# A change to a kernel

A Trainium2 kernel in raw Bass. Each change is traced through the code before it is run; then its result is given, and at the end why.

## The inputs

From the reference program:

~~~python
D_MODEL = 1024
BATCH = 1
SEQ = 2048
DEPTH = 1
DEC_BATCH = 8
DEC_SEQ = 16
PAST_LEN = 1024
CHUNK = 64
D_MIX = D_MODEL
D_A = D_MIX // 2
A_GROUPS = 4
A_GROUP_DIM = D_A // A_GROUPS
GMLP_CHUNK = 128
D_B = D_MIX - D_A
B_HEADS = 8
B_HEAD_DIM = D_B // B_HEADS
CONV_WIDTH = 4
LRU_C = 8.0
N_GROUPS = 4
EXPERTS_PER_GROUP = 8
N_EXPERTS = N_GROUPS * EXPERTS_PER_GROUP
TOP_K_INNER = 2
D_EXPERT = D_MODEL // 2
MOE_BLOCK = 128
EPS = 1e-6
kernel_name = "hymba_gmlp_rglru_hier_moe_stream_step"
~~~

The reference program's inputs, by name, type and shape:

~~~text
x_prompt: float32 [1, 2048, 1024]
x_sample: float32 [8, 16, 1024]
state_conv: float32 [1, 8, 3, 512]
state_rglru: float32 [1, 8, 512]
norm1_g: float32 [1, 1024]
w_in: float32 [1, 1024, 2048]
gmlp_ln_g: float32 [1, 512]
gmlp_ln_b: float32 [1, 512]
gmlp_w_s: float32 [1, 4, 128, 128]
gmlp_b_s: float32 [1, 4, 128]
conv_w: float32 [1, 4, 512]
conv_b: float32 [1, 512]
lru_w_a: float32 [1, 8, 64, 64]
lru_b_a: float32 [1, 8, 64]
lru_w_x: float32 [1, 8, 64, 64]
lru_b_x: float32 [1, 8, 64]
lru_lambda: float32 [1, 512]
w_out: float32 [1, 1024, 1024]
norm2_g: float32 [1, 1024]
router_group_w: float32 [1, 1024, 4]
router_group_b: float32 [1, 4]
router_expert_w: float32 [1, 1024, 32]
router_expert_b: float32 [1, 32]
expert_w_gate: float32 [1, 32, 1024, 512]
expert_w_up: float32 [1, 32, 1024, 512]
expert_w_down: float32 [1, 32, 512, 1024]
final_norm_g: float32 [1024]
~~~

## The kernel

This version passes the check below. Parts that the changes do not touch are left out, as marked.

~~~python
from contextlib import ExitStack
import concourse.bass as bass
from concourse import mybir
ALU = mybir.AluOpType
ACT = mybir.ActivationFunctionType
AX = mybir.AxisListType
F32 = mybir.dt.float32
U32 = mybir.dt.uint32
I32 = mybir.dt.int32
BF16 = mybir.dt.bfloat16
P = 128
D = 1024
KD = D // P
DA = 512
NC = DA // P
GT = 2
G = GT * P
SEQ = 2048
NPG = SEQ // G
STREAMS, FRAMES = 8, 16
NTOK = SEQ + STREAMS * FRAMES
NTILE = NTOK // P
TAPS = 4
NG, EPG = 4, 8
NE = NG * EPG
DE = 512
KE = DE // P
SIZES = (180, 156, 140, 132, 128)
CH = SIZES[0]
R1 = CH - P
RT = 64
CPE = -(-NTOK // CH)
SLOTS = CPE * CH
TMIN = 66
NW = NE + 1
EPS = 1e-6
GELU_C = 0.7978845608028654
BANKS = 8
BANK = 512
N_PAD = 96
RG = 4
LH = P // 2
DW = D + 16
FAR = 65536
class PsumJobs:
    def __init__(self, segments, begins):
        self.first, self.per, self.where = {}, {}, {}
        done = [0] * BANKS
        for name, times, jobs in segments:
            per = [0] * BANKS
            fresh = 0
            for job in jobs:
# ... lines 53 to 56 left out
                per[b] += 1
            self.first[name], self.per[name] = [d - begins.get(name, 0) * p for d, p in zip(done, per)], per
            done = [d + times * p for d, p in zip(done, per)]
    def bank(self, seg, job):
        return self.where[seg, job][0]
    def before(self, seg, it, job):
        b, u = self.where[seg, job]
        return it * self.per[seg][b] + (self.first[seg][b] + u)
def group_jobs(tiles, prev, ahead, plain=False):
    jobs = []
    for t in range(2):
        jobs += [f"xb{t}"] + ([f"lp{t - 1}"] if 0 < t <= prev else [])
        jobs += [f"h2T{t}a", f"h2T{t}b"] if t < prev else []
    jobs += (["lg0"] if prev else []) + ["v0"] + (["lp1"] if prev > 1 else [])
    jobs += [f"v{t}" for t in range(1, tiles)] + (["lg1"] if prev > 1 else [])
    jobs += [f"ga{c}" for c in range(NC)] + ["gg0", "gg1"] + (["pf"] if prev else [])
    jobs += [f"s{t}" for t in range(tiles)] + ["u0", "u1"]
    jobs += [f"xT{j}" for j in range(4)] if ahead else []
    return jobs + (["p2", "p4", "p1", "p5", "p6", "p3", "p7@p2"] if not plain
                   else [f"o{t}{h}" for t in range(tiles) for h in range(2)])
PAIRS = range(KD // 2)
JOBS = PsumJobs([
    ("start", 1, ["gb0", "gb1"] + [f"xT{j}" for j in range(4)]),
    ("first", 1, group_jobs(GT, 0, GT, True)),
    ("loop", NPG - 2, group_jobs(GT, GT, GT)),
    ("final", 1, group_jobs(GT, GT, 1)),
# ... lines 83 to 88 left out
def squares(g, what, t):
    if what == "in":
        if isinstance(g, int) and g == 0:
            return t
        return (g - 1) * 2 * GT + GT + t
    if isinstance(g, int) and g >= NPG - 1:
        return (NPG - 1) * 2 * GT + GT + 1 + (g - NPG + 1) * GT + t
    return g * 2 * GT + 2 * GT + t
def hymba_step(nc, a):
    with ExitStack() as ctx:
        def sb(name, shape, dt=F32):
            return ctx.enter_context(nc.sbuf_tensor(name, shape, dt))
        def sem(name):
            return ctx.enter_context(nc.semaphore(name))
        acc = nc.dram_tensor("acc_rows", [NTOK, DW], F32).ap()
        mixed = nc.dram_tensor("w_mixed", [3, P, 4 * BANK], F32).ap()
        h2_rows = nc.dram_tensor("h2_rows", [NTOK, D], F32).ap()
        table = nc.dram_tensor("slot_table", [NE * SLOTS + CH, 2], U32).ap()
# ... lines 107 to 141 left out
        before = sb("before", [P, P], BF16)
# ... lines 143 to 227 left out
        ps = [ctx.enter_context(nc.psum_tensor(f"ps{b}", [P, BANK], F32)) for b in range(BANKS)]
# ... lines 229 to 287 left out
        w_loaded = [[sem(f"w_loaded{i}{x}") for x in ("gu", "d")] for i in range(2)]
        ix_loaded = sem("ix_loaded")
        xg_loaded = sem("xg_loaded")
        sg_ready = sem("sg_ready")
        nx_loaded = sem("nx_loaded")
# ... lines 293 to 312 left out
        def wait(eng, s, value):
            if not (isinstance(value, int) and value <= 0):
                eng.wait_ge(s, value)
        def wait_full(eng, seg, it, job):
            eng.wait_ge(psum_full[JOBS.bank(seg, job)], JOBS.before(seg, it, job) + 1)
            return ps[JOBS.bank(seg, job)]
        def wait_free(eng, seg, it, job):
            wait(eng, psum_read[JOBS.bank(seg, job)], JOBS.before(seg, it, job))
            return ps[JOBS.bank(seg, job)]
        def wait_out(eng, seg, it, job):
            eng.wait_ge(psum_read[JOBS.bank(seg, job)], JOBS.before(seg, it, job) + 1)
        def full(seg, job):
            return psum_full[JOBS.bank(seg, job)]
        def read(seg, job):
            return psum_read[JOBS.bank(seg, job)]
        pads = iter(range(N_PAD))
        def carry(eng):
            n = next(pads)
            return eng.tensor_tensor(pad[:, n:n + 1], mhalf[:, 0:1], mhalf[:, 0:1], ALU.mult)
        N_CONST = 12
        def size_ends(eng):
            return [0] + [eng.value_load(plan[0:1, 2 * P + k:2 * P + k + 1], min_val=2 * k + 4, max_val=P - 2)
                          for k in range(len(SIZES))]
        def rest_width(size):
            return RT // 2 if size - P <= RT // 2 else RT
        block = ctx.enter_context(nc.Block())
        @block.sync
        def _(sp):
            def load_x(g, t, dst, s):
                sp.dma_start(dst[:, t], a["x"].rearrange("(n p) d -> n p d", p=P)[bass.ds(g * GT + t, 1)]
                             .rearrange("a p d -> p (a d)")).then_inc(s[t], 16)
# ... lines 344 to 347 left out
            def load_w(lo, n, s):
                sp.dma_start(w_in_v[:, :, lo:lo + n], win[:, :, lo:lo + n]).then_inc(s, 16)
# ... lines 350 to 398 left out
            def quarter(i, j):
                return a["w_out"].rearrange("(k p) n -> p k n", p=P)[:, 4 * i:4 * i + 4, j * BANK:(j + 1) * BANK]
            def load_q(s, src):
                sp.dma_start(w_q[s], src).then_inc(wo_loaded[s], 16)
            def load_mixed(s, i):
                sp.dma_start(w_flat[s], mixed[i]).then_inc(wo_loaded[s], 16)
            for s, (i, j) in ((3, (0, 0)), (2, (0, 1)), (1, (1, 0)), (0, (1, 1))):
                load_q(s, quarter(i, j))
            def keep_mixed():
                sp.wait_ge(mix_ready, 2)
                sp.dma_start(mixed[1], w_flat[2]).then_inc(wo_loaded[2], 16)
                sp.wait_ge(mix_ready, 4)
                sp.dma_start(mixed[0], w_flat[0]).then_inc(wo_loaded[0], 16)
                sp.dma_start(mixed[2], w_flat[1]).then_inc(wo_loaded[1], 16)
                sp.wait_ge(wo_loaded[2], 32)
                load_q(2, quarter(0, 0))
                sp.wait_ge(wo_loaded[0], 32)
                load_q(0, quarter(1, 0))
            def rows(dst, g, t):
                n = g * GT + t
                return dst[0:NTOK].rearrange("(n p) d -> n p d", p=P)[bass.ds(n, 1)].rearrange("a p d -> p (a d)")
            def group(seg, it, g, nxt, tiles):
                for t in range(nxt):
                    if t == 0:
                        wait_full(sp, seg, it, "xT3")
                    load_x(g + 2, t, xa, xa_loaded)
                def store_x1(t, job):
                    wait_out(sp, seg, it, job)
                    sp.dma_start(rows(acc, g, t)[:, 0:D], xr[:, t]).then_inc(acc_stored[t], 16)
                if seg in ("loop", "final"):
                    wait_full(sp, seg, it, "p2")
                    load_mixed(0, 0)
                    wait_full(sp, seg, it, "p4")
                    load_q(1, quarter(1, 1))
                    wait_full(sp, seg, it, "p1")
                    load_mixed(2, 1)
                    if seg == "final":
                        wait_full(sp, seg, it, "p5")
                        load_q(3, quarter(0, 1))
                    wait_full(sp, seg, it, "p6")
                    load_q(0, quarter(1, 0))
                    if seg != "final":
                        wait_full(sp, seg, it, "p3")
                        load_mixed(1, 2)
                    store_x1(0, "p3")
                    wait_full(sp, seg, it, "p7")
                    load_q(2, quarter(0, 0))
                    store_x1(1, "p7")
                else:
                    for t in range(tiles):
                        store_x1(t, f"o{t}1")
                for t in range(tiles):
                    sp.wait_ge(h2_ready[t], g + 1)
                    sp.dma_start(rows(h2_rows, g, t), h2[:, t]).then_inc(h2_stored[t], 16)
            def next_xr(seg, it, g, tiles):
                for t in range(tiles):
                    sp.wait_ge(h2_stored[t], 16 * g)
                    sp.wait_ge(acc_stored[t], 16 * g)
                    load_x(g, t, xr, xr_loaded)
            group("first", 0, 0, GT, GT)
            sp.dma_start(g2c[:], a["norm2_g"].rearrange("a (k p) -> p k a", p=P), allow_slow_non_contiguous=True).then_inc(g2c_loaded, 16)
            keep_mixed()
# ... lines 461 to 466 left out
            group("final", 0, NPG - 1, 0, GT)
            sp.wait_ge(halo_ready, 1 + NPG)
            sp.dma_start(a["conv_p"], xbT[:, :, 0:TAPS - 1]).then_inc(state_out, 16)
            sp.wait_ge(h_ready, NPG)
            sp.dma_start(a["h_p"], hlast[:]).then_inc(state_out, 16)
            next_xr("last", 0, NPG, 1)
            sp.wait_ge(vn_ready, GT * NPG + 1)
            sp.dma_start(a["v_s"], vn[:, 0]).then_inc(state_out, 16)
            wait_out(sp, "last", 0, "xb1")
            for c in range(NC):
                sp.dma_start(a["conv_s"][:, c], xbs[:, c, :, FRAMES:FRAMES + TAPS - 1]).then_inc(state_out, 16)
            sp.wait_ge(h_ready, NPG + 1)
            sp.dma_start(a["h_s"], h0s[:]).then_inc(state_out, 16)
            wait_full(sp, "last", 0, "u1")
            def gate_up(e, i):
                for dst, src in ((wg_e[i], a["w_gate"]), (wu_e[i], a["w_up"])):
                    sp.dma_start(dst, src.rearrange("e (k p) f -> e p k f", p=P)[bass.ds(e, 1)]
                                 .rearrange("a p k f -> p (a k) f")).then_inc(w_loaded[i][0], 16)
            def down(e, i):
                sp.dma_start(wd_e[i], a["w_down"].rearrange("e (f p) d -> e p f d", p=P)[bass.ds(e, 1)]
                             .rearrange("a p f d -> p (a f) d")).then_inc(w_loaded[i][1], 16)
            gate_up(0, 0)
            group("last", 0, NPG, 0, 1)
            down(0, 0)
            sp.wait_ge(xn_ready, GT * NPG + 1)
            sp.dma_start(g1b[:], a["final_g"].broadcast_to([P, D])).then_inc(fg_loaded, 16)
            sp.wait_ge(acc_stored[0], 16 * (NPG + 1))
            sp.wait_ge(h2_stored[0], 16 * (NPG + 1))
            wait_out(sp, "early", 0, "plan")
            chunks = sp.value_load(plan[0:1, 2 * P + len(SIZES) - 1:2 * P + len(SIZES)], min_val=2 * len(SIZES) + 2, max_val=P - 2)
            def expert(q):
                return sp.value_load(plan[0:1, bass.ds(q, 1)], min_val=0, max_val=NE - 1)
            e = expert(1)
            gate_up(e, 1)
            down(e, 1)
            e = expert(2)
            wait_full(sp, "early", 0, "lgu")
            gate_up(e, 0)
            wait_full(sp, "early", 0, "rs")
            down(e, 0)
            e = expert(3)
            wait_full(sp, "chunk", 1, f"gu{KE - 1}")
            gate_up(e, 1)
            wait_full(sp, "chunk", 1, "rs")
            down(e, 1)
            with sp.Fori(4, chunks, 2) as q:
                for i in range(2):
                    e = expert(q + i)
                    wait_full(sp, "chunk", q + i - 2, f"gu{KE - 1}")
                    gate_up(e, i)
                    wait_full(sp, "chunk", q + i - 2, "rs")
                    down(e, i)
            sp.wait_ge(state_out, 16 * (NC + 4))
            for t in range(GT):
                n = NPG + (t == 0)
                sp.wait_ge(acc_stored[t], 16 * n)
                sp.wait_ge(h2_stored[t], 16 * n)
        @block.gpsimd
        def _(pool):
            def made(ins, s=const_pool):
                ins.then_inc(s, 1)
# ... lines 528 to 549 left out
            def root(col, n):
                pool.wait_ge(sq_ready, n + 1)
                carry(pool)
                nc.gpsimd.tensor_scalar(rstd[:, col:col + 1], ssq[:, col:col + 1], 1.0 / D, EPS, ALU.mult,
                                        ALU.add).then_inc(rs_link, 1)
                pool.wait_ge(rs_link, n + 1)
                nc.gpsimd.tensor_tensor(rstd[:, col:col + 1], rstd[:, col:col + 1], mhalf[:, 0:1],
                                        ALU.pow).then_inc(rs_ready, 1)
# ... lines 558 to 574 left out
            def scatter(n, t):
                pool.wait_ge(slot_ready, n + 1)
                carry(pool)
                for k in range(2):
                    pool.indirect_dma_start(table, bass.IndirectOffsetOnAxis(ap=slot[:, t, k:k + 1], axis=0),
                                            pay[:, t, k, :], None).then_inc(scattered, 16)
            def mix():
                wait_full(pool, "first", 0, "o11")
                nc.gpsimd.tensor_tensor(w_flat[3], w_flat[2], w_flat[3], ALU.subtract).then_inc(mix_ready, 1)
                nc.gpsimd.tensor_tensor(w_flat[2], w_flat[0], w_flat[2], ALU.subtract).then_inc(mix_ready, 1)
                pool.wait_ge(mix_ready, 1)
                nc.gpsimd.tensor_tensor(w_flat[0], w_flat[0], w_flat[3], ALU.subtract).then_inc(mix_ready, 1)
                pool.wait_ge(mix_ready, 3)
                nc.gpsimd.tensor_tensor(w_flat[1], w_flat[1], w_flat[0], ALU.subtract).then_inc(mix_ready, 1)
            def gather(h, tokens=NTOK):
                n = half_rows[h]
                pool.indirect_dma_start(xg[0:n, h, :], None, h2_rows[0:tokens],
                                        bass.IndirectOffsetOnAxis(ap=idx_in[0:n, h, 0:1], axis=0),
                                        bounds_check=tokens - 1, oob_is_err=False).then_inc(xg_loaded, 16)
            def early_index():
                pool.wait_ge(scattered, 16 * 2 * GT * NPG)
                pool.dma_start(idx_in[:, 0, :], table[0:P]).then_inc(ix_loaded, 16)
            def early_rows():
                for t in range(GT):
                    pool.wait_ge(h2_stored[t], 16 * NPG)
                pool.wait_ge(q_ready, NPG + 1)
                pool.wait_ge(ix_loaded, 16)
                gather(0, SEQ)
            def group(g, tiles, prev, ahead):
                for t in range(tiles):
                    pool.wait_ge(var_ready, g * GT + t + 1)
                    carry(pool)
                    nc.gpsimd.tensor_scalar(vrs[:, t], vmv[:, t, :, 1], EPS, None, ALU.add).then_inc(vrs_link, 1)
                    pool.wait_ge(vrs_link, g * GT + t + 1)
                    nc.gpsimd.tensor_tensor(vrs[:, t], vrs[:, t], mhalf[:], ALU.pow).then_inc(vrs_ready, 1)
                for t in range(ahead):
                    root(t, squares(g + 1, "in", t))
                for t in range(prev):
                    scatter((g - 1) * GT + t, t)
                if ahead == 0:
                    early_index()
                for t in range(tiles):
                    root(GT + t, squares(g, "x1", t))
                if ahead == 0:
                    early_rows()
                if prev:
                    pool.wait_ge(scattered, 16 * 2 * GT * g)
                    pool.nop().then_inc(pay_free, 1)
# ... lines 623 to 631 left out
            def load_index_at(row, dst, s):
                pool.dma_start(dst[:, 0, :], table[bass.ds(row, P)]).then_inc(s, 16)
                pool.dma_start(dst[0:R1, 1, :], table[P:][bass.ds(row, R1)]).then_inc(s, 16)
            pool.dma_start(idx_in[0:R1, 1, :], table[P:CH]).then_inc(ix_loaded, 16)
            load_index_at(0, idx_nx, nx_loaded)
            for t in range(GT):
                pool.wait_ge(h2_stored[t], 16 * (NPG + (t == 0)))
                pool.wait_ge(acc_stored[t], 16 * (NPG + (t == 0)))
            wait_full(pool, "last", 0, "o01")
            pool.wait_ge(ix_loaded, 32)
            gather(1)
            wait_out(pool, "early", 0, "plan")
            chunks = pool.value_load(plan[0:1, 2 * P + len(SIZES) - 1:2 * P + len(SIZES)], min_val=2 * len(SIZES) + 2, max_val=P - 2)
            final_q = pool.value_load(plan[0:1, 2 * P + len(SIZES):2 * P + len(SIZES) + 1], min_val=2 * len(SIZES) + 1, max_val=P - 3)
            def load_index(q, dst, s):
                row = pool.value_load(plan[0:1, bass.ds(q + P, 1)], min_val=0, max_val=NE * SLOTS)
                load_index_at(row, dst, s)
            def carried(n):
                pool.wait_ge(moe_carry, n)
                carry(pool).then_inc(moe_carry, 1)
            def gather_rows():
                for h in range(2):
                    gather(h)
            pool.wait_ge(xg_loaded, 32)
            load_index(1, idx_in, ix_loaded)
            pool.wait_ge(ix_loaded, 64)
            wait_full(pool, "early", 0, "p3")
            wait_full(pool, "early", 0, "l1")
            gather_rows()
            load_index_at(0, idx_y, y_stored)
            pool.nop().then_inc(yrs_ready, 1)
            pool.nop().then_inc(moe_carry, 5)
            def fetch_rows():
                for h, n in enumerate(half_rows):
                    pool.indirect_dma_start(part[0:n, h, :], None, acc,
                                            bass.IndirectOffsetOnAxis(ap=idx_out[0:n, h, 0:1], axis=0),
                                            bounds_check=NTOK - 1, oob_is_err=False).then_inc(part_loaded, 16)
            def roots(n, halves=half_rows):
                pool.wait_ge(ysq_ready, 2 * n + 1 + len(halves))
                carried(7 * n + 3)
                nc.gpsimd.tensor_scalar(rstd[:, 0:2], ssq[:, 0:2], 1.0 / D, EPS, ALU.mult,
                                        ALU.add).then_inc(yms_ready, 1)
                pool.wait_ge(yms_ready, n)
                nc.gpsimd.tensor_tensor(rstd[:, 0:2], rstd[:, 0:2], mhalf[:, 0:2], ALU.pow).then_inc(yrs_ready, 1)
            def store_rows(n, c, done, halves=half_rows):
                pool.wait_ge(iy_ready, n)
                pool.wait_ge(yfin_ready, done)
                carried(c)
                for h, r in enumerate(halves):
                    pool.indirect_dma_start(a["y"], bass.IndirectOffsetOnAxis(ap=idx_y[0:r, h, 0:1], axis=0),
                                            yfin[h], None,
                                            bounds_check=NTOK - 1, oob_is_err=False).then_inc(y_stored, 16)
            def row_numbers(n):
                nc.gpsimd.tensor_copy(tok2[:, :, 0:1], idx_out[:, :, 0:1]).then_inc(tok_link, 1)
                pool.wait_ge(tok_link, n + 1)
                nc.gpsimd.tensor_tensor(tok2[:, :, 1:2], tok2[:, :, 0:1], far[:], ALU.add).then_inc(tok_ready, 1)
            def next_rows(q, c):
                pool.wait_ge(nx_loaded, 32 * q + 32)
                carried(c)
                nc.gpsimd.tensor_copy(idx_out[:], idx_nx[:]).then_inc(io_ready, 1)
                pool.wait_ge(io_ready, q + 1)
                carried(c + 1)
                fetch_rows()
                row_numbers(q)
            def more_rows(q, seg, c):
                pool.wait_ge(ix_loaded, 32 * q + 96)
                wait_full(pool, seg, q, "xT3")
                carried(c)
                gather_rows()
                load_index(q + 1, idx_nx, nx_loaded)
            def finish(q, more):
# ... lines 703 to 709 left out
                if more:
                    pool.wait_ge(xg_loaded, 32 * q + 64)
                    load_index(q + 2, idx_in, ix_loaded)
                roots(q)
                pool.wait_ge(part_stored, 32 * q)
# ... lines 715 to 720 left out
            pool.wait_ge(marks_ready, 3)
            pool.wait_ge(xg_loaded, 64)
            load_index(2, idx_in, ix_loaded)
            next_rows(0, 5)
            more_rows(0, "early", 7)
# ... lines 726 to 731 left out
            store_rows(chunks, 7 * chunks + 4, 2 * final_q + 1, half_rows[0:1])
            pool.wait_ge(xg_loaded, 32 * chunks + 32)
            pool.wait_ge(nx_loaded, 32 * chunks)
            pool.wait_ge(part_stored, 32 * final_q)
            pool.wait_ge(y_stored, 32 * chunks + 16)
        @block.tensor
        def _(pe):
            def inputs(seg, it, tiles, have):
                n = tiles * P
                pe.wait_ge(xn_ready, have)
                for j in range(4):
                    bank = wait_free(pe, seg, it, f"xT{j}")
                    for kk in range(2):
                        for t in range(tiles):
                            mm = pe.transpose(bank[:, kk * n + t * P:kk * n + (t + 1) * P],
                                              xa[:, t, (2 * j + kk) * P:(2 * j + kk + 1) * P], ident[:])
                    mm.then_inc(full(seg, f"xT{j}"), 1)
            def group(seg, it, g, tiles, prev, ahead):
                n = tiles * P
                def channels(kind, lo, p):
                    bank = wait_free(pe, seg, it, f"{kind}{p}")
                    for cc in range(2):
                        col = lo + (2 * p + cc) * P
                        for k in range(KD):
                            mm = pe.matmul(bank[:, cc * n:(cc + 1) * n], w_in_v[:, k, col:col + P], hT[:, k, 0:n],
                                           start=(k == 0), stop=(k == KD - 1))
                    mm.then_inc(full(seg, f"{kind}{p}"), 1)
                def first_use(s, count):
                    if seg == "first":
                        pe.wait_ge(s, count)
                first_use(xb_loaded, 16)
# ... lines 763 to 774 left out
                for t in range(tiles):
                    bank = wait_free(pe, seg, it, f"v{t}")
                    for k in range(KD):
                        if t == 1 and prev > 1 and k == 0:
                            halves(seg, it, 1)
                        if t == 1 and prev > 1 and k == 4:
                            fold_halves(seg, it, 1)
                        mm = pe.matmul(bank[:, :], hT[:, k, t * P:(t + 1) * P], w_in_v[:, k, DA:2 * DA],
                                       start=(k == 0), stop=(k == KD - 1))
                    mm.then_inc(full(seg, f"v{t}"), 1)
                if prev > 1 and tiles == 1:
                    halves(seg, it, 1)
                first_use(const_dma, 16 * N_CONST)
                for p in range(2):
                    banks = [wait_free(pe, seg, it, f"ga{2 * p + h}") for h in range(2)]
                    for cc in range(2):
                        c = 2 * p + cc
                        pe.wait_ge(xc_ready, NC * g + c + 1)
                        for h in range(2):
# ... lines 794 to 796 left out
                            if cc:
                                mm.then_inc(full(seg, f"ga{2 * p + h}"), 1)
                    if prev > 1 and tiles == 1 and p == 0:
                        fold_halves(seg, it, 1)
                first_use(w1_loaded[3], 16)
# ... lines 802 to 815 left out
                for p in range(2):
                    channels("u", 0, p)
                if ahead:
                    inputs(seg, it, ahead, (g + 1) * GT + ahead)
                if seg in ("loop", "final"):
                    products(seg, it, g)
                else:
                    where, counts = (((3, 2), (1, 0)), (1, 1, 1, 1)) if seg == "first" else \
                        (((2, 3), (0, 1)), (2 * NPG + 1, 2 * NPG - 1, 2 * NPG + 1, 2))
                    wait_out(pe, seg, it, "u1")
                    for x, count in enumerate(counts):
                        pe.wait_ge(wo_loaded[x], 16 * count)
                    for t in range(tiles):
                        for i in range(2):
                            if i:
                                pe.wait_ge(cat_ready, g + 1)
                            for h in range(2):
                                bank = wait_free(pe, seg, it, f"o{t}{h}")
                                for k in range(4):
                                    mm = pe.matmul(bank[:, :], catT[:, 4 * i + k, t * P:(t + 1) * P],
                                                   w_q[where[i][h]][:, k, :], start=(i == 0 and k == 0),
                                                   stop=(i == 1 and k == 3))
                                if i:
                                    mm.then_inc(full(seg, f"o{t}{h}"), 1)
                if ahead:
                    wait_out(pe, seg, it, "xT3")
            def products(seg, it, g):
                def product(job, lhs, s):
                    bank = wait_free(pe, seg, it, job)
                    for k in range(4):
                        mm = pe.matmul(bank[:, :], lhs[:, k, :], w_q[s][:, k, :], start=(k == 0), stop=(k == 3))
                    mm.then_inc(full(seg, job), 1)
# ... lines 848 to 880 left out
            def halves(seg, it, t):
                bank = wait_free(pe, seg, it, f"lp{t}")
                wait_out(pe, seg, it, f"h2T{t}b")
                for k in range(0, KD, 2):
                    for h in range(2):
                        mm = pe.matmul(bank[h * LH:(h + 1) * LH, 0:P], rw[:, k + h, :], h2T[:, k + h, :],
                                       start=(k == 0), stop=(k == KD - 2))
                mm.then_inc(full(seg, f"lp{t}"), 1)
            def fold_halves(seg, it, t):
                bank = wait_free(pe, seg, it, f"lg{t}")
                wait_out(pe, seg, it, f"lp{t}")
                pe.matmul(bank[:, 0:NG + NE], lgT[:], fold[:], start=True, stop=True).then_inc(full(seg, f"lg{t}"), 1)
            def logits(seg, it, t):
                bank = wait_free(pe, seg, it, f"lg{t}")
                wait_out(pe, seg, it, f"h2T{t}b")
                if seg == "tail":
                    pe.wait_ge(rwg_ready, 1)
                for k in range(KD):
                    mm = pe.matmul(bank[:, 0:NG + NE], h2T[:, k, :], rw[:, k, 0:NG + NE], start=(k == 0), stop=(k == KD - 1))
                mm.then_inc(full(seg, f"lg{t}"), 1)
            def count_places(seg, it, tiles, gp):
                bank = wait_free(pe, seg, it, "pf")
                n = tiles * NE
                pe.wait_ge(hot_ready, gp * GT + tiles)
                pe.matmul(bank[:, 0:n], before[:], picked[:, 0:tiles, :], start=True, stop=True)
                mm = pe.matmul(bank[:, n:2 * n], each[:], picked[:, 0:tiles, :], start=True, stop=True)
                mm.then_inc(full(seg, "pf"), 1)
            def keep_awake(n):
                for _ in range(n):
                    pe.matmul(ps[BANKS - 1][:, 0:P], ones[:, 0:P], ones[:, 0:P], start=True, stop=True)
# ... lines 911 to 920 left out
            wait_out(pe, "start", 0, "xT3")
            group("first", 0, 0, GT, 0, GT)
            pe.wait_ge(const_dve, 3)
            pe.wait_ge(fold_ready, 2)
            with pe.Fori(1, NPG - 1) as g:
                group("loop", g - 1, g, GT, GT, GT)
            group("final", 0, NPG - 1, GT, GT, 1)
            group("last", 0, NPG, 1, GT, 0)
            turn("tail", 0, 0, NPG)
            logits("tail", 0, 0)
            def columns(seg, q, n, size):
                pe.wait_ge(xg_loaded, 32 * n + 32)
                for j in PAIRS:
                    bank = wait_free(pe, seg, q, f"xT{j}")
                    for k in range(2):
                        for h, n in enumerate((P, TMIN) if size > P else (P,)):
                            at = k * (BANK // 2) + h * P
                            mm = pe.transpose(bank[:, at:at + n], xg[0:n, h, (2 * j + k) * P:(2 * j + k + 1) * P],
                                              ident[0:n, 0:n])
                    mm.then_inc(full(seg, f"xT{j}"), 1)
            def plan_rows():
                bank = wait_free(pe, "early", 0, "plan")
                pe.wait_ge(diag_ready, 1)
                for i in range(2):
                    mm = pe.matmul(bank[:, i * P:(i + 1) * P], ones[:, 0:P], diag[:, i, :], start=True, stop=True)
                mm.then_inc(full("early", "plan"), 1)
            def gate_up(seg, q, i, f, size, between=None):
                bank = wait_free(pe, seg, q, f"gu{f}")
                for m, w in enumerate((wg_e[i], wu_e[i])):
                    if m and between:
                        between()
                    for k in range(KD):
                        mm = pe.matmul(bank[:, m * CH:m * CH + size], w[:, k, f * P:(f + 1) * P],
                                       xTm[:, k, 0:size],
                                       start=(k == 0), stop=(k == KD - 1))
                mm.then_inc(full(seg, f"gu{f}"), 1)
            def rest_rows(seg, q, i, size):
                bank = wait_free(pe, seg, q, "rs")
                w = rest_width(size)
                n = D * w // P
                for f in range(KE):
                    for x in range(P // w):
                        mm = pe.matmul(bank[x * w:(x + 1) * w, 0:n], hTm[:, f, P:P + w], wd_e[i][:, f, x * n:(x + 1) * n],
                                       start=(f == 0), stop=(f == KE - 1))
                mm.then_inc(full(seg, "rs"), 1)
            def early_chunk():
                count_places("tail", 0, 1, NPG)
                pe.wait_ge(xg_loaded, 16)
                for j in PAIRS:
                    bank = wait_free(pe, "early", 0, f"p{j}")
                    for k in range(2):
                        mm = pe.transpose(bank[:, k * P:(k + 1) * P], xg[:, 0, (2 * j + k) * P:(2 * j + k + 1) * P], ident[:])
                    mm.then_inc(full("early", f"p{j}"), 1)
                pe.wait_ge(w_loaded[0][0], 32)
                wait_out(pe, "early", 0, "p3")
                for f in range(KE - 1):
                    gate_up("early", 0, 0, f, P)
                gate_up("early", 0, 0, KE - 1, P, plan_rows)
                wait_out(pe, "early", 0, f"gu{KE - 1}")
                pe.wait_ge(w_loaded[0][1], 16)
                for x in range(2):
                    rows = wait_free(pe, "early", 0, f"m{x}")
                    for f in range(KE):
                        mm = pe.matmul(rows[:, :], hTm[:, f, 0:P], wd_e[0][:, f, x * BANK:(x + 1) * BANK],
                                       start=(f == 0), stop=(f == KE - 1))
                    mm.then_inc(full("early", f"m{x}"), 1)
                pe.wait_ge(xg_loaded, 32)
                for j in range(2):
                    bank = wait_free(pe, "early", 0, f"l{j}")
                    for k in range(4):
                        kk = 4 * j + k
                        mm = pe.transpose(bank[:, k * TMIN:(k + 1) * TMIN], xg[0:TMIN, 1, kk * P:(kk + 1) * P],
                                          ident[0:TMIN, 0:TMIN])
                    mm.then_inc(full("early", f"l{j}"), 1)
                bank = wait_free(pe, "early", 0, "lgu")
                wait_out(pe, "early", 0, "l0")
                wait_out(pe, "early", 0, "l1")
                for k in range(KD):
                    for m, w in enumerate((wg_e[0], wu_e[0])):
                        mm = pe.matmul(bank[m * RT:(m + 1) * RT, :], xTm[:, k, P:P + RT], w[:, k, :],
                                       start=(k == 0), stop=(k == KD - 1))
# ... lines 1002 to 1014 left out
            def chunk(q, i, size):
                pe.wait_ge(w_loaded[i][0], 16 * (q - i) + 32)
                for f in range(KE):
                    gate_up("chunk", q, i, f, size)
                columns("chunk", q, q + 1, size)
                wait_out(pe, "chunk", q, f"gu{KE - 1}")
                pe.wait_ge(w_loaded[i][1], 8 * (q - i) + 16)
                def token_rows(job, lo, n):
                    bank = wait_free(pe, "chunk", q, job)
                    for f in range(KE):
                        mm = pe.matmul(bank[:, 0:n], hTm[:, f, 0:P], wd_e[i][:, f, lo:lo + n],
                                       start=(f == 0), stop=(f == KE - 1))
                    mm.then_inc(full("chunk", job), 1)
# ... lines 1028 to 1041 left out
        def _(act):
            def h2_columns(seg, it, t, gp, sq_n):
                if seg != "tail":
                    act.wait_ge(sq_ready, sq_n)
                for i, half in enumerate("ab"):
                    bank = wait_full(act, seg, it, f"h2T{t}{half}")
                    nc.scalar.copy(h2T[:, 4 * i:4 * i + 4, :], bank[:, :].rearrange("p (k n) -> p k n", k=4))\
                        .then_inc(read(seg, f"h2T{t}{half}"), 1)
            def halves(seg, it, t):
                bank = wait_full(act, seg, it, f"lp{t}")
                nc.scalar.copy(lgT[:], bank[:, 0:P]).then_inc(read(seg, f"lp{t}"), 1)
            def router_exp(t, gp):
                act.wait_ge(dv_ready, gp * GT + t + 1)
                nc.scalar.activation(dv[:, t, 0:NG + 1], dv[:, t, 0:NG + 1], ACT.Exp).then_inc(dve_exp, 1)
            def square(src, col, n, junk=h2T[:].rearrange("p a b -> p (a b)")):
                wait(act, sq_ready, n)
                nc.scalar.activation(junk, src, ACT.Square,
                                     accum_out=ssq[:, col:col + 1]).then_inc(sq_ready, 1)
            def input_columns(seg, it, tiles):
                n = tiles * P
                for j in range(4):
                    bank = wait_full(act, seg, it, f"xT{j}")
                    nc.scalar.copy(hT[:, 2 * j:2 * j + 2, 0:n], bank[:, 0:2 * n].rearrange("p (k n) -> p k n", k=2))\
                        .then_inc(read(seg, f"xT{j}"), 1)
            def group(seg, it, g, tiles, prev, ahead):
                n = tiles * P
                act.wait_ge(halo_ready, g + 1)
# ... lines 1069 to 1085 left out
                def next_squares():
                    for t in range(ahead):
                        act.wait_ge(xa_loaded[t], 16 * g + 32)
                        square(xa[:, t], t, squares(g + 1, "in", t))
                if seg != "first":
                    next_squares()
                for j in range(NC):
# ... lines 1093 to 1100 left out
                    ins.then_inc(read(seg, f"ga{j}"), 1)
                if seg == "first":
                    next_squares()
                    act.wait_ge(table_ready, 16 * 6)
# ... lines 1105 to 1122 left out
                nc.scalar.activation(gt[:, :, 0:n], gt[:, :, 0:n], ACT.Tanh, scale=GELU_C).then_inc(gth_ready, 1)
                if ahead:
                    input_columns(seg, it, ahead)
                if seg == "last":
                    return
# ... lines 1128 to 1141 left out
            nc.scalar.activation(lamt[:, 2], lamt[:, 1], ACT.Ln, bias=ones[:, 0:1]).then_inc(act_link, 1)
            group("first", 0, 0, GT, 0, GT)
            with act.Fori(1, NPG - 1) as g:
                group("loop", g - 1, g, GT, GT, GT)
# ... lines 1146 to 1152 left out
            def x_columns(seg, q, size):
                for j in PAIRS:
                    bank = wait_full(act, seg, q, f"xT{j}")
                    nc.scalar.copy(xTm[:, 2 * j:2 * j + 2, 0:size], bank[:, :].rearrange("p (x n) -> p x n", x=2)[:, :, 0:size])\
                        .then_inc(read(seg, f"xT{j}"), 1)
            def row_squares(n, halves=half_rows):
                for h, r in enumerate(halves):
                    act.wait_ge(added, 2 * n + 1 + h)
                    act.wait_ge(ysq_ready, 2 * n + 1 + h)
                    act.wait_ge(yrs_ready, n)
                    nc.scalar.activation(junk[0:r], ysb[0:r, h, 0:D], ACT.Square, accum_out=ssq[0:r, h:h + 1])\
                        .then_inc(ysq_ready, 1)
            def chunk(q, size):
                for f in range(KE):
                    if f == KE - 1:
                        row_squares(q)
                    bank = wait_full(act, "chunk", q, f"gu{f}")
                    nc.scalar.activation(sg[:, f, 0:size], bank[:, 0:size], ACT.Silu).then_inc(sg_ready, 1)
                x_columns("chunk", q, size)
                act.wait_ge(part_stored, 32 * q)
                act.wait_ge(yfin_ready, 2 * q)
                for x in range(2):
                    token_rows("chunk", q, x, BANK // 2 if x and size == P else BANK)
            def token_rows(seg, q, x, n):
                bank = wait_full(act, seg, q, f"m{x}")
                nc.scalar.copy(ysb[:, 0, x * BANK:x * BANK + n], bank[:, 0:n]).then_inc(read(seg, f"m{x}"), 1)
# ... lines 1179 to 1207 left out
        def _(dve):
            V = nc.vector
            def linked(s):
                state = [0, 0]
                def start(base):
                    state[0], state[1] = base, 0
                def link(ins):
                    state[1] += 1
                    ins.then_inc(s, 1)
                    dve.wait_ge(s, state[0] + state[1])
                return start, link, state
# ... lines 1219 to 1221 left out
            start_p, plink, plan_n = linked(dve_plan)
            def input_rows(g, tiles):
                for t in range(tiles):
                    dve.wait_ge(rs_ready, squares(g, "in", t) + 1)
                    V.scalar_tensor_tensor(out=xa[:, t], in0=xa[:, t], scalar=rstd[:, t:t + 1], in1=g1b[:],
                                           op0=ALU.mult, op1=ALU.mult).then_inc(xn_ready, 1)
# ... lines 1228 to 1254 left out
            MAIN, CHOOSE, ASSIGN = 22, 13, 9
            def group(seg, it, g, tiles, prev, ahead):
# ... lines 1257 to 1276 left out
                if prev > 0:
                    choose(seg, it, 0, g - 1)
                if seg == "first":
                    dve.wait_ge(const_dma, 16 * N_CONST)
                for t in range(tiles):
                    bank = wait_full(dve, seg, it, f"v{t}")
                    for c in range(NC):
                        ins = V.bn_stats(vst[:, t, c, :], bank[:, c * P:(c + 1) * P])
                    link(ins)
                    carry(dve)
                    for c in range(NC):
                        ins = V.bn_aggr(vmv[:, t, c, :], vst[:, t, c, :])
                    ins.then_inc(var_ready, 1)
                    dve.wait_ge(vrs_ready, g * GT + t + 1)
                    for c in range(NC):
                        ins = V.tensor_scalar(vn[:, t, c * P:(c + 1) * P], bank[:, c * P:(c + 1) * P],
                                              vmv[:, t, c, 0:1], vrs[:, t, c:c + 1], ALU.subtract, ALU.mult)
                    ins.then_inc(read(seg, f"v{t}"), 1)
                    if t == 0 and prev > 1:
                        choose(seg, it, 1, g - 1)
                    wait_out(dve, seg, it, f"v{t}")
                    link(V.tensor_tensor(vn[:, t], vn[:, t], lngb[:], ALU.mult))
                    V.tensor_tensor(vn[:, t], vn[:, t], lnbb[:], ALU.add).then_inc(vn_ready, 1)
                wait_out(dve, seg, it, f"ga{NC - 1}")
                if seg == "first":
                    dve.wait_ge(table_ready, 16 * 6)
                iv, rv, av, qv = ri[:, 1, :, 0:n], ri[:, 0, :, 0:n], aT[:, :, 0:n], qT[:, :, 0:n]
                link(V.tensor_tensor(iv, iv, xcT[:, :, 0:n], ALU.mult))
                dve.wait_ge(at_ready, NC * g + NC)
                link(V.tensor_tensor(qv, av, av, ALU.mult))
                V.scalar_tensor_tensor(out=qv, in0=qv, scalar=1.0, in1=rv, op0=ALU.add, op1=ALU.mult).then_inc(q_ready, 1)
                def spatial_sums():
                    for t in range(tiles):
                        bank = wait_full(dve, seg, it, f"s{t}")
                        if seg == "last":
                            for c in range(NC):
                                ins = V.tensor_tensor(
                                    sS[:, c, 0:n].rearrange("p (s f) -> p s f", f=FRAMES),
                                    bank[:, c * P:(c + 1) * P].rearrange("p (s f) -> p s f", f=FRAMES),
                                    bsb[:, c:c + 1, 0:FRAMES].broadcast_to([P, STREAMS, FRAMES]), ALU.add)
                        else:
                            ins = V.tensor_tensor(sS[:, :, t * P:(t + 1) * P], bank[:, :].rearrange("p (c n) -> p c n", c=NC),
                                                  bsb[:], ALU.add)
                        ins.then_inc(read(seg, f"s{t}"), 1)
                        wait_out(dve, seg, it, f"s{t}")
                if seg == "last":
                    spatial_sums()
                dve.wait_ge(gain_ready, g + 1)
                link(V.tensor_tensor(iv, iv, qv, ALU.mult))
                if seg == "last":
                    at_first, b_first = (x[:, :, 0:P:FRAMES] for x in (aT, ri[:, 1]))
                    link(V.tensor_tensor(h0s[:], at_first, h0s[:], ALU.mult))
# ... lines 1329 to 1341 left out
                def mixer_a():
                    for p in range(2):
                        bank = wait_full(dve, seg, it, f"u{p}")
                        V.tensor_tensor(catT[:, 2 * p:2 * p + 2, 0:n], bank[:, 0:2 * n].rearrange("p (c n) -> p c n", c=2),
                                        sS[:, 2 * p:2 * p + 2, 0:n], ALU.mult).then_inc(read(seg, f"u{p}"), 1)
                if seg == "last":
                    for t in range(prev):
                        dve.wait_ge(h2_stored[t], 16 * g)
                    mixer_a()
                wait_out(dve, seg, it, "gg1")
                gv, tv = gS[:, :, 0:n], gt[:, :, 0:n]
                link(V.tensor_scalar(tv, tv, 0.044715, 1.0, ALU.mult, ALU.add))
                V.tensor_tensor(tv, tv, gv, ALU.mult).then_inc(gin_ready, 1)
                if prev:
                    take_places(seg, it, prev)
                if seg != "last":
                    spatial_sums()
                dve.wait_ge(gth_ready, g + 1)
                link(V.scalar_tensor_tensor(out=tv, in0=tv, scalar=1.0, in1=gv, op0=ALU.add, op1=ALU.mult))
                for t in range(prev):
                    dve.wait_ge(h2_stored[t], 16 * g)
                V.scalar_tensor_tensor(out=catT[:, NC:, 0:n], in0=tv, scalar=0.5, in1=qv, op0=ALU.mult,
                                       op1=ALU.mult).then_inc(cat_ready, 1)
                if seg == "first":
                    dve.wait_ge(g1_loaded, 16)
                input_rows(g + 1, ahead)
                if seg != "last":
                    mixer_a()
                if seg in ("loop", "final"):
                    a1, a2 = catT[:, 0:4], catT[:, 4:8]
                    wait_out(dve, seg, it, "u1")
                    dve.wait_ge(cat_ready, g + 1)
                    V.tensor_tensor(sums[:, 0], a1[:, :, P:], a2[:, :, P:], ALU.add).then_inc(sum_ready, 1)
                    V.tensor_tensor(a1[:, :, P:], a1[:, :, 0:P], a1[:, :, P:], ALU.subtract).then_inc(sum_ready, 1)
                    dve.wait_ge(sum_ready, 4 * g - 3)
                    V.tensor_tensor(sums[:, 1], sums[:, 0], a1[:, :, 0:P], ALU.subtract).then_inc(sum_ready, 1)
                if prev:
                    assign(seg, it, prev, g - 1)
                if seg in ("loop", "final"):
                    dve.wait_ge(sum_ready, 4 * g - 1)
                    wait_full(dve, seg, it, "p2")
                    V.tensor_tensor(a2[:, :, 0:P], a2[:, :, 0:P], sums[:, 1], ALU.subtract).then_inc(sum_ready, 1)
                if seg == "last":
                    dve.wait_ge(g2c_loaded, 16)
                    wait_full(dve, seg, it, "lg1")
                    V.tensor_tensor(rw[:], rw[:], g2c[:].broadcast_to([P, KD, LH]),
                                    ALU.mult).then_inc(rwg_ready, 1)
                for t in range(tiles):
                    dve.wait_ge(xr_loaded[t], 16 * g + 16)
                def add(job, t, h):
                    bank = wait_full(dve, seg, it, job)
                    x = xr[:, t, h * BANK:(h + 1) * BANK]
                    return V.tensor_tensor(x, bank[:, :], x, ALU.add)
# ... lines 1395 to 1422 left out
                for t in range(tiles):
                    dve.wait_ge(rs_ready, squares(g, "x1", t) + 1)
                    V.scalar_tensor_tensor(out=h2[:, t], in0=xr[:, t], scalar=rstd[:, GT + t:GT + t + 1], in1=g2b[:],
                                           op0=ALU.mult, op1=ALU.mult).then_inc(h2_ready[t], 1)
                if seg == "first":
                    assert main[1] == MAIN, main[1]
            def choose(seg, it, t, gp):
# ... lines 1430 to 1463 left out
            def take_places(seg, it, tiles):
                bank = wait_full(dve, seg, it, "pf")
                V.tensor_copy(places[:, 0:64 * tiles], bank[:, 0:64 * tiles]).then_inc(read(seg, "pf"), 1)
            def assign(seg, it, tiles, gp):
                bank = places
                wait_out(dve, seg, it, "pf")
                for t in range(tiles):
# ... lines 1471 to 1491 left out
                    assert assign_n[1] == ASSIGN, assign_n[1]
            group("first", 0, 0, GT, 0, GT)
            dve.wait_ge(const_pool, 9)
            with dve.Fori(1, NPG - 1) as g:
# ... lines 1496 to 1503 left out
            def gated(seg, q, f, size):
                bank = ps[JOBS.bank(seg, f"gu{f}")]
                dve.wait_ge(sg_ready, KE * q + f + 1)
                V.tensor_tensor(hTm[:, f, 0:size], bank[:, CH:CH + size], sg[:, f, 0:size], ALU.mult)\
                    .then_inc(read(seg, f"gu{f}"), 1)
# ... lines 1509 to 1564 left out
            V.tensor_copy(plan[0:1, 0:2 * P], bank[0:1, 0:2 * P]).then_inc(read("early", "plan"), 1)
# ... lines 1566 to 1581 left out
            def norm_rows(n, halves=half_rows):
                dve.wait_ge(y_stored, 32 * n)
                dve.wait_ge(oy_ready, n)
                V.tensor_copy(idx_y[:, :, 0:1], offy[:]).then_inc(iy_ready, 1)
                dve.wait_ge(yrs_ready, n + 1)
                for h, r in enumerate(halves):
                    V.scalar_tensor_tensor(out=yfin[h], in0=ysb[0:r, h, 0:D], scalar=rstd[0:r, h:h + 1],
                                           in1=g1b[0:r], op0=ALU.mult, op1=ALU.mult).then_inc(yfin_ready, 1)
# ... lines 1590 to 1603 left out
            def rest_rows(seg, q, size):
                bank = wait_full(dve, seg, q, "rs")
                w = rest_width(size)
                n = D * w // P
                for x in range(P // w):
                    ins = V.tensor_copy(ysb[0:size - P, 1, x * n:(x + 1) * n], bank[x * w:x * w + size - P, 0:n])
                ins.then_inc(read(seg, "rs"), 1)
            def early_chunk():
                bank = wait_full(dve, "early", 0, "lgu")
                dve.wait_ge(sgl_ready, 1)
                V.tensor_tensor(hrow[0:RT], bank[RT:, :], sgl, ALU.mult).then_inc(read("early", "lgu"), 1)
                bank = wait_full(dve, "early", 0, "lh")
                V.tensor_copy(hTm[:, :, P:CH], bank[:, 0:KE * TMIN].rearrange("p (f n) -> p f n", f=KE)[:, :, 0:R1])\
                    .then_inc(read("early", "lh"), 1)
                rest_rows("early", 0, CH)
                wait_out(dve, "early", 0, "rs")
# ... lines 1620 to 1630 left out
def kernel(**inputs):
# ... lines 1632 to 1656 left out
    aps = {n: nc.dram_tensor(f"in_{n}", v.shape, F32, kind="ExternalInput").ap() for n, v in arrays.items()}
    aps |= {n: nc.dram_tensor(f"out_{n}", v, F32, kind="ExternalOutput").ap() for n, v in outs.items()}
# ... lines 1659 to 1667 left out
~~~

## The check

Each version is built for the chip and then run in the instruction-level simulator with its race detector on. The run must end, and the outputs must be finite and agree with the reference within bounds. A version can fail by a data race, a semaphore race, a deadlock, NaN or inf, wrong values, a read of memory that it has not written, or a refusal by the build. The simulator fills memory that was never written with NaN and refuses most reads of bytes that still belong to an earlier tile. The race detector takes semaphore waits and drains, with what follows from them, as order. Queue order serves between TensorE's matmuls and transposes, except in the row-tile case below; on another engine it does not order a compute instruction's write after an earlier compute instruction's read, whatever the distance. It also counts as data races, when nothing orders them, two engines on one PSUM bank and 32-partition quadrant, reads included; two matmuls from different row tiles of one tiling mode into one bank and quadrant; and two Pool instructions in which different Q7 cores both read or both write the same 16 partitions, the cores being counted from each operand's start partition. A wait on an engine's compute instruction covers its earlier compute instructions. Most reads of SBUF or PSUM bytes last written under another tensor's name are refused, padding included.

## Change 1, to the kernel above

~~~diff
--- before.py
+++ after.py
@@ -487,6 +487,7 @@
                              .rearrange("a p f d -> p (a f) d")).then_inc(w_loaded[i][1], 16)
             gate_up(0, 0)
             group("last", 0, NPG, 0, 1)
+            sp.wait_ge(xg_loaded, 16)
             down(0, 0)
             sp.wait_ge(xn_ready, GT * NPG + 1)
             sp.dma_start(g1b[:], a["final_g"].broadcast_to([P, D])).then_inc(fg_loaded, 16)
@@ -497,7 +498,9 @@
             def expert(q):
                 return sp.value_load(plan[0:1, bass.ds(q, 1)], min_val=0, max_val=NE - 1)
             e = expert(1)
+            sp.wait_ge(ix_loaded, 64)
             gate_up(e, 1)
+            sp.wait_ge(xg_loaded, 48)
             down(e, 1)
             e = expert(2)
             wait_full(sp, "early", 0, "lgu")
@@ -656,8 +659,9 @@
             load_index(1, idx_in, ix_loaded)
             pool.wait_ge(ix_loaded, 64)
             wait_full(pool, "early", 0, "p3")
+            gather(0)
             wait_full(pool, "early", 0, "l1")
-            gather_rows()
+            gather(1)
             load_index_at(0, idx_y, y_stored)
             pool.nop().then_inc(yrs_ready, 1)
             pool.nop().then_inc(moe_carry, 5)
@@ -944,11 +948,9 @@
                 for i in range(2):
                     mm = pe.matmul(bank[:, i * P:(i + 1) * P], ones[:, 0:P], diag[:, i, :], start=True, stop=True)
                 mm.then_inc(full("early", "plan"), 1)
-            def gate_up(seg, q, i, f, size, between=None):
+            def gate_up(seg, q, i, f, size):
                 bank = wait_free(pe, seg, q, f"gu{f}")
                 for m, w in enumerate((wg_e[i], wu_e[i])):
-                    if m and between:
-                        between()
                     for k in range(KD):
                         mm = pe.matmul(bank[:, m * CH:m * CH + size], w[:, k, f * P:(f + 1) * P],
                                        xTm[:, k, 0:size],
@@ -973,9 +975,10 @@
                     mm.then_inc(full("early", f"p{j}"), 1)
                 pe.wait_ge(w_loaded[0][0], 32)
                 wait_out(pe, "early", 0, "p3")
-                for f in range(KE - 1):
+                for f in range(KE):
+                    if f == KE - 1:
+                        plan_rows()
                     gate_up("early", 0, 0, f, P)
-                gate_up("early", 0, 0, KE - 1, P, plan_rows)
                 wait_out(pe, "early", 0, f"gu{KE - 1}")
                 pe.wait_ge(w_loaded[0][1], 16)
                 for x in range(2):
@@ -1302,6 +1305,8 @@
                     dve.wait_ge(table_ready, 16 * 6)
                 iv, rv, av, qv = ri[:, 1, :, 0:n], ri[:, 0, :, 0:n], aT[:, :, 0:n], qT[:, :, 0:n]
                 link(V.tensor_tensor(iv, iv, xcT[:, :, 0:n], ALU.mult))
+                if seg != "first":
+                    input_rows(g + 1, ahead)
                 dve.wait_ge(at_ready, NC * g + NC)
                 link(V.tensor_tensor(qv, av, av, ALU.mult))
                 V.scalar_tensor_tensor(out=qv, in0=qv, scalar=1.0, in1=rv, op0=ALU.add, op1=ALU.mult).then_inc(q_ready, 1)
@@ -1364,7 +1369,7 @@
                                        op1=ALU.mult).then_inc(cat_ready, 1)
                 if seg == "first":
                     dve.wait_ge(g1_loaded, 16)
-                input_rows(g + 1, ahead)
+                    input_rows(g + 1, ahead)
                 if seg != "last":
                     mixer_a()
                 if seg in ("loop", "final"):
~~~

### Trace

1. Hunks in order.
- sp: `sp.wait_ge(xg_loaded, 16)` before `down(0, 0)` (wd_e[0], w_loaded[0][1]).
- sp: `ix_loaded` 64 before `gate_up(e, 1)`, and `xg_loaded` 48 before `down(e, 1)`.
- Pool: `gather_rows()` becomes `gather(0)`, the wait on "l1", `gather(1)` (xg halves, idx_in, xg_loaded).
- PE: `gate_up` loses `between`.
- PE: `plan_rows()` now runs before the last gate_up of the early chunk (banks of "plan" and "gu3").
- DVE: for seg != "first", `input_rows(g + 1, ahead)` moves up before the wait on `at_ready` (xa, rstd, g1b, rs_ready, xn_ready).
- DVE: the old call stays only in the "first" branch.

2. Can the first sp wait hang? The first +16 is `gather(0, SEQ)` in `early_rows`, in Pool's last group, after `root(GT + t, squares(g, "x1", t))`. It needs `h2_stored[t]` 16*8, `q_ready` 9 and `ix_loaded` 16. The sp stores for h2 of group 7 were issued in group "final". sp's own group "last" already waits `h2_ready[0]` 9, which needs that same Pool root. Nothing there needs `down(0, 0)`, so the wait ends. PE's need for it, `pe.wait_ge(w_loaded[0][1], 16)`, comes after PE's own wait on xg_loaded 16.

3. Can the second pair hang? ix_loaded goes 16 (early_index), 32 (idx_in half 1), 64 (the two DMAs of `load_index(1, ...)`). That load follows plan and xg_loaded 32. Plan needs `w_loaded[0][0]` 32, from `gate_up(0, 0)`, issued long before. The third gather needs ix_loaded 64 and "p3", which PE issues after xg_loaded 16. None of these needs expert 1's weights; those are first used in chunk 1. So 48 is reached, and no cycle closes through sp.

4. Is 48 a well-defined count? Gathers 1 and 2 give 32, and `pool.wait_ge(xg_loaded, 32)` stands before gathers 3 and 4. Gather 4 waits for "l1" but not for gather 3 to land, so both may be in flight when sp waits for 48. The Trainium skill's DMA page says a shared semaphore can then be filled partly by the later DMA. Does sp rest data on it? sp next writes wd_e[1], which no gather touches, so early passage harms no bytes. A detector of semaphore races could still object. The kernel already has a like shape: `pe.wait_ge(xg_loaded, 16)` against gather 2, whose waits printed just before it (`h2_stored`, `acc_stored`, "o01", `ix_loaded` 32) are none of them on `xg_loaded`. Lines 623 to 631 are left out, so that likeness is not complete. This remains a possible fault, not a shown one.

5. Does the earlier third gather overwrite live rows? It writes xg half 0. Its early readers are the transposes `xg[:, 0, ...]` into p0 to p3, and `wait_full(pool, "early", 0, "p3")` stands before it; TensorE matmuls complete in program order, so p3's increment covers p0 to p2. Half 1 is read by l0 and l1, and `gather(1)` follows the l1 wait. The indices are covered by `pool.wait_ge(ix_loaded, 64)`; idx_in is next overwritten after xg_loaded 64. `columns` still waits 64.

6. Does the earlier plan interfere? Formerly plan's matmuls ran between the gate and up halves of gu3, with gu3's bank still unread. Had both jobs shared a bank, the later one's `wait_free` could not have been met, so the banks differ. Plan now needs `diag_ready` before gu3's gate half; that half gave no increment of its own, so DVE could not have been waiting for it to make diag. gu0 to gu2 still come before plan. Per-bank counts come from JOBS and are unchanged. In gu3 the second `start=True` follows the finished gate half, so clearing bits loses no open sum.

7. Does the moved `input_rows` hang? Take g = 1: it waits rs_ready `squares(2, "in", t) + 1`, that is 7 and 8 (1*4 + 2 + t + 1). Pool's `root(t, ...)` precedes its scatter and needs only vrs of both tiles and ACT's squares. DVE has finished its v tiles. ACT runs `next_squares()` before the loop that increments read of ga0 to ga3, and DVE has already passed `wait_out(dve, seg, it, f"ga{NC - 1}")`. The xa rows of g + 1 were asked for in the preceding sp group, after its "xT3". A middle trip is alike. In "final", g = 7, t = 0, the value is 31 (7*4 + 2 + 0 + 1), ahead = 1. In "last", ahead = 0 and no instruction is emitted. Closed.

8. Are the bytes safe? xa[:, t] is written in place after ACT's square has read it: sq_ready to Pool to rs_ready to DVE. rstd columns 0 and 1 are rewritten only after the next squares, which need xa reloaded, which needs xT3, which needs xn_ready. g1b was awaited in "first" by `dve.wait_ge(g1_loaded, 16)`; sp's final_g load still waits `xn_ready` GT * NPG + 1, the last input row. xn_ready cannot run a group ahead, since the next xa load follows xT3. `input_rows` uses no `link`, so MAIN = 22 stays.

9. Did anyone lean on xn_ready as a sign that DVE had passed later work? Formerly PE's wait in `inputs` also covered the catT write with `cat_ready`, since that preceded the input rows on DVE.
- xT banks have their own `wait_free`, and hT is rewritten only after xT full, behind PE's u matmuls.
- DVE's subtraction into `a2[:, :, 0:P]` waits for "p2" full, which suggests that p2 reads the lower half of a2. Its order after the catT write now depends on a wait inside `products`; lines 848 to 880 are left out. The printed output branch has an explicit `pe.wait_ge(cat_ready, g + 1)` even in "first", where xn_ready already covered it. That habit is a hint only.
- ACT's rewriting of gt and gS in the next group comes after its x1 squares of this group, which need DVE's additions into xr, later than catT. Sound as far as printed.

10. Weighing. No hang and no overwritten bytes follow from the printed lines. The riskiest new access is the early in-place write of xa, closed by `dve.wait_ge(rs_ready, squares(g, "in", t) + 1)`. Two doubts remain: a missing cat_ready wait inside `products`, which would be a data race, and the intermediate count 48, which would be a semaphore race. Neither is shown, and the second has a passing likeness. The forecast is a pass.

Verdict before the run: it passes the check (chance of passing: 66 in 100).

### Result

The version failed with a semaphore race.

~~~text
SemaphoreRace: SP (I-325) waits for semaphore $189 xg_loaded >= 48, which can be met by Pool (I-746) (incremented it to 48) and also by Pool (I-750) (incremented it to 64): on hardware the wait may pass after either.
~~~

## Trying a fix

Step 4 found this fault: I-746 is the third gather and I-750 the fourth, either able to satisfy SP I-325 at `xg_loaded` 48. The fourth increment can be ordered after the third; a Pool wait before `gather(1)` supplies that and keeps SP's earlier weight load.

~~~diff
--- before.py
+++ after.py
@@ -662,4 +662,5 @@
             gather(0)
             wait_full(pool, "early", 0, "l1")
+            pool.wait_ge(xg_loaded, 48)
             gather(1)
             load_index_at(0, idx_y, y_stored)
~~~

With `pool.wait_ge(xg_loaded, 48)` in front, the increment to 64 follows every increment that SP's wait counted. The third gather needs nothing that Pool does later, so the wait ends. SP's wait for 16 has the likeness of PE's passing one. The remaining risk is a second fault: the moved `input_rows` may leave a left-out read of catT in `products` without order. A pass is the likelier outcome. Chance of passing: 83 in 100.

The patched version passed the check.

The run confirms that ordering the fourth gather after the third removes the fault; the patched version was not run on a chip. The patch cures it and keeps the wait for 48. It gives up the overlap of those two gathers, and the `idx_y` load queues behind them. The cause's "keeps SP's earlier weight load" misleads: `sp.wait_ge(xg_loaded, 48)` holds `down(e, 1)` back. Waiting for 64 there is another place to mend.

## Why change 1 failed

The rule is the one printed in the message: a wait must not be one that either of two unordered increments can meet. An increment that the wait did not count, but that can help to meet it, is safe only when it is ordered after the wait, or after the increments that the wait counted. Before the change both gathers were issued together too, but no printed wait asked for the value between them; Pool and `columns` wait for 64.

On a chip only the checker's objection would remain: the wait guards `down(e, 1)`, which writes `wd_e[1]` and reads nothing from `xg`, and the kernel before the change issued that load without this wait (not run on a chip).

The trace in hindsight. Step 4 went wrong, and step 10 with it. Step 4 had the pair, then asked whether SP relies on any bytes. That decides harm on a chip but not the check, whose list includes "a semaphore race".

It also leaned on a likeness, `pe.wait_ge(xg_loaded, 16)` in the passing kernel, while noting that the waits around it were not all printed. The lines left out may hold a wait that orders the first two gathers, so the likeness proved nothing about 48. The printed lines were enough: no wait on `xg_loaded` stood between `gather(0)` and `gather(1)`, against a wait for the value in between. The wait on "l1" that does stand there orders nothing after the third gather, because PE makes l1 after waiting only for `xg_loaded` 32.

The other doubt, a missing `cat_ready` order inside `products`, was not reported. The patched version keeps the same moved `input_rows` and passed.

To carry over. When a change adds a wait on a semaphore that several instructions increment, check that every increment the wait does not count, but that can help to meet it, is ordered, directly or through other waits, after the wait or after the increments that it counts. Otherwise add such an order or wait for the total of all those in flight, even where the wait guards no data.
